# A change to a kernel

A Trainium2 kernel in raw Bass. Each change is traced through the code before it is run; then its result is given, and at the end why.

## The inputs

From the reference program:

~~~python
D_MODEL = 2048
BATCH = 1
SEQ = 256
DEPTH = 1
CONV_CH = 1024
CONV_K = 31
N_HEADS = 8
QK_NOPE = 128
QK_ROPE = 64
V_HEAD = 128
QK_HEAD = QK_NOPE + QK_ROPE
Q_LORA = 768
KV_LORA = 512
ATTN_CH = N_HEADS * V_HEAD
MIX_WIDTH = CONV_CH + ATTN_CH
IN_COLS = 2 * CONV_CH + Q_LORA + KV_LORA + QK_ROPE
ROPE_THETA = 10000.0
Q_BLOCK = 128
D_FF = ((8 * D_MODEL // 3 + 255) // 256) * 256
EPS = 1e-6
POOL_WIDTH = D_MODEL // 2
POOL_WINDOWS = (2, 4, 8, 16)
POOL_GROUP = POOL_WIDTH // len(POOL_WINDOWS)
LRU_WIDTH = D_MODEL // 2
LRU_HEADS = 8
LRU_HEAD_DIM = LRU_WIDTH // LRU_HEADS
CONV_WIDTH = 4
LRU_C = 8.0
MIX_WIDTH_2 = POOL_WIDTH + LRU_WIDTH
IN_PROJ_WIDTH = POOL_WIDTH + 2 * LRU_WIDTH
PEER_HEADS = 8
PEER_N_KEYS = 128
PEER_N_EXPERTS = PEER_N_KEYS * PEER_N_KEYS
PEER_D_KEY = 256
PEER_HALF = PEER_D_KEY // 2
PEER_TOPK = 16
PEER_CHUNK = 128
_drawn_inputs = setup_inputs
def setup_inputs(seed=0):
    out = dict(first_inputs(seed))
    for name, value in second_inputs(seed + 1).items():
        if name != "x":
            out[name + "_2"] = value
    return out
def setup_inputs(seed=0):
    import zlib
    import numpy as np
    out = dict(_drawn_inputs(seed))
    spreads = {}
    factors = {'conv_ln_b': 3.154,
     'norm1_g_2': 3.928,
     'pool_b_2': 7.617,
     'pool_scale_2': 18.987,
     'conv_b_2': 12.506,
     'gate_a_b_2': 64.0,
     'gate_x_b_2': 50.406,
     'norm2_g_2': 30.272,
     'norm_f_g_2': 7.851}
    for name, (base, spread) in spreads.items():
        noise = np.random.default_rng([zlib.crc32(name.encode()), seed]).standard_normal(out[name].shape)
        drawn = base * np.exp(spread * noise) if base else spread * noise
        out[name] = __import__('jax').numpy.asarray(drawn.astype(out[name].dtype))
    for name, factor in factors.items():
        out[name] = (out[name] * factor).astype(out[name].dtype)
    return out
~~~

## The kernel

This version passes the check below. Parts that the changes do not touch are left out, as marked.

~~~python
from contextlib import ExitStack
import numpy as np
import concourse.bass as bass
from concourse import mybir
ALU = mybir.AluOpType
ACT = mybir.ActivationFunctionType
AX = mybir.AxisListType
F32 = mybir.dt.float32
F32R = mybir.dt.float32r
I32 = mybir.dt.int32
U32 = mybir.dt.uint32
P = 128
S = 256
TT = S // P
D = 2048
DT = D // P
CONV_CH = 1024
CT = CONV_CH // P
CONV_K = 31
HEADS = 8
NOPE, ROPE, VH = 128, 64, 128
QK = NOPE + ROPE
QLT = 768 // P
KVT = 512 // P
DFF = 5632
FT = DFF // P
EPS = 1e-6
# ... lines 28 to 34 left out
PH = 8
NKEY = 128
# ... lines 37 to 57 left out
ROW_AT = {what: j for j, what in enumerate(ROW_ORDER)}
# ... lines 59 to 61 left out
    before, uses, count, plan = {}, {}, {}, []
# ... lines 63 to 72 left out
        before[b] = (user, count[user])
    return plan
ROW_PLAN = row_buffers()
RING = 4
UNIT = 2048
KU = 8
CG = 256
HCH = 16
CHUNKS = [(c, min(HCH, FT - c)) for c in range(0, FT, HCH)]
def unit_plan():
    seq = [("in1", 26, True), ("kraw", 1, False), ("ukv", HEADS // 2, False), ("uq", HEADS, False), ("out1", 16, True)]
# ... lines 84 to 96 stand in the diff
            else:
                n_plain += 1
# ... lines 99 to 111 stand in the diff
    (("norm1_g_2", 16), ("pool_b_2", 8), ("pool_scale_2", 8), ("conv_b_2", 8), ("gate_a_b_2", 8), ("gate_x_b_2", 8),
     ("lru_lambda_2", 8), ("norm2_g_2", 16), ("conv_w_2", LCONV * 8)),
    (("conv_w_lo", 16 * CT),),
    (("conv_w_hi", (CONV_K - 16) * CT),),
)
def param_columns():
    at, col = {}, 0
    for tile in PARAM_TILES:
        for name, rows in tile:
            at[name] = col
            col += rows
# ... lines 123 to 129 stand in the diff
        base = -(-nc.sbuf_base // 64) * 64
        place = {}
        at = base
        for name, words in (("raw", RING * UNIT), ("whi", 4 * 1024), ("wlo", 4 * 1024), ("xhi", DT * S), ("xlo", DT * S),
                            ("res", DT * S), ("tmp", DT * S), ("mix", DT * S), ("arena", 10240), ("rest", 4736), ("spare", 960)):
            place[name] = at
            at += words * 4
        def sb(name, region, start, shape, dt=F32):
            return nc.alloc_sbuf_tensor_at(name, shape, dt, offset=place[region] + 4 * start)
        raw = sb("raw", "raw", 0, [P, RING, UNIT])
# ... lines 140 to 142 left out
        xhi, xlo = x_split[:, :, 0, :], x_split[:, :, 1, :]
        res = sb("res", "res", 0, [P, DT, S])
        tmp = sb("tmp", "tmp", 0, [P, DT, S])
        mix = sb("mix", "mix", 0, [P, DT, S])
        r_at = [0]
        def keep(name, shape, dt=F32):
            n = int(np.prod(shape[1:]))
            t = sb(name, "rest", r_at[0], shape, dt)
            r_at[0] += -(-n // 8) * 8
            assert r_at[0] <= 4736
            return t
        par = keep("par", [P, NPARAM])
        ident = keep("ident", [P, P])
        ones = keep("ones", [P, P])
        rotT = keep("rotT", [P, P])
        freq_row = keep("freq_row", [1, P])
        mask = keep("mask", [P, 3, P])
        meansq = keep("meansq", [P, S])
# ... lines 161 to 167 stand in the diff
        expert = keep("expert", [P, SLOTS], I32)
        dots = keep("dots", [P, SLOTS])
        sq_sum_at = r_at[0]
# ... lines 171 to 180 stand in the diff
        kv_lat = sb("kv_lat", "arena", 5872, [P, KVT, S])
        k_raw = sb("k_raw", "arena", 6896, [P, S])
        sig = sb("sig", "arena", 7152, [P, 2, 2, S])
        sq_ln = sb("sq_ln", "arena", 2048, [P, CT, S])
        rot = sb("rot", "arena", 7152, [P, HEADS // 2, S])
        mean_b = sb("mean_b", "arena", 8176, [P, S])
        angle = sb("angle", "arena", 8432, [P, S])
# ... lines 188 to 211 left out
        keysT = sb("keysT", "tmp", 0, [P, 2 * PH, NKEY])
# ... lines 213 to 222 left out
        wq = [sb(f"wq{m}", region, start, [P, KU, 2, P]) for m, (region, start) in enumerate(wq_homes)]
        qh = sq_r
        sc = [sb(f"sc{t}", "xhi", t * 2 * PH * NKEY, [P, PH, 2, NKEY]) for t in range(TT)]
# ... lines 226 to 235 left out
        pl_all = ctx.enter_context(nc.psum_tensor("pl", [P, 2048], F32))
        pg_all = ctx.enter_context(nc.psum_tensor("pg", [P, 2048], F32))
        pl = [pl_all[:, n * 512:(n + 1) * 512] for n in range(4)]
        pg = [pg_all[:, n * 512:(n + 1) * 512] for n in range(4)]
        def parts(pair):
            v = pl_all[:, pair * 1024:(pair + 1) * 1024].rearrange("p (f h s) -> p f h s", f=2, h=2)
# ... lines 242 to 248 stand in the diff
        w_hi = sem("w_hi")
        w_lo = sem("w_lo")
        piece_used = sem("piece_used")
        hi_used = sem("hi_used")
        gained = sem("gained")
        plain_used = sem("plain_used")
# ... lines 255 to 270 stand in the diff
        norm_inv = sem("norm_inv")
        norm_rstd = sem("norm_rstd")
        norm_out = sem("norm_out")
# ... lines 274 to 321 left out
        pool_done = sem("pool_done")
        pool_y = sem("pool_y")
# ... lines 324 to 332 left out
        lru_y = sem("lru_y")
        out2_ready = sem("out2_ready")
# ... lines 335 to 342 stand in the diff
        wq_used = sem("wq_used")
        q0_done = sem("q0_done")
# ... lines 345 to 371 left out
        def landed(unit):
            return 16 * LOADS[unit]
# ... lines 374 to 379 left out
        def col(name, t=0, n=1):
            return par[:, PC[name] + t:PC[name] + t + n]
        def conv_tap(k, c):
            return col("conv_w_lo", k * CT + c) if k < 16 else col("conv_w_hi", (k - 16) * CT + c)
        def plain(unit, *shape):
            n = int(np.prod(shape))
            v = raw[:, unit % RING, 0:n]
# ... lines 387 to 393 stand in the diff
            return UNIT0[name] + 2 * (g - first)
# ... lines 395 to 402 stand in the diff
                split, count = FREE[unit - RING]
                s = w_lo if split else plain_used
                if i is None:
                    sp.wait_ge(s, count)
                else:
                    sp.wait_ge(s, i * step + (count - step))
            def split_unit(unit, src, k=KU):
                dst = raw[:, unit % RING, 0:k * CG].rearrange("p (k c) -> p k c", k=k)
                sp.dma_start(dst, src).then_inc(slot_full[unit % RING], 16)
            def block_of(w, k0, k, cols, c=CG):
                return w[0, k0 * P:(k0 + k) * P, cols:cols + c].rearrange("(k p) c -> p k c", p=P)
            def group(unit, w, cols):
                for half in range(2):
                    slot_free(unit + half)
                    split_unit(unit + half, block_of(w, half * KU, KU, cols))
            def groups(unit, n, parts, halves_first=False):
                for m in range(4):
                    j, half = (m % 2, m // 2) if halves_first else (m // 2, m % 2)
                    w, cols, step, k0, k = parts[j]
                    slot_free(unit + m)
                    split_unit(unit + m, block_of(w, k0 + half * k, k, cols), k)
                with sp.Fori(1, n) as i:
                    for j, (w, cols, step, k0, k) in enumerate(parts):
                        for half in range(2):
                            u = unit + 2 * j + half
# ... lines 428 to 463 stand in the diff
                w = plain(u, QLT // 2, 2 * QK)
                for a in range(2):
                    for at, c, m in ((a * NOPE, 0, NOPE), (2 * NOPE + a * ROPE, NOPE, ROPE)):
                        src = block_of(A["w_uq"], half * QLT // 2, QLT // 2, (2 * n + a) * QK + c, m)
                        sp.dma_start(w[:, :, at:at + m], src).then_inc(slot_full[u % RING], 16)
            groups(UNIT0["out1"], 4, [(A["w_out"], j * CG, 2 * CG, 0, KU) for j in range(2)], True)
            for j, (t0, n) in enumerate(CHUNKS):
                groups(UNIT0[f"gu{j}"], n // 2, [(A[w], t0 * P, CG, 0, KU) for w in ("w_gate", "w_up")], j == 0)
                groups(UNIT0[f"down{j}"], 4, [(A["w_down"], a * CG, 2 * CG, t0, n // 2) for a in range(2)])
# ... lines 473 to 478 left out
            for n, w in enumerate(("gate_a_w_2", "gate_x_w_2")):
                u = UNIT0["gates"] + n
                slot_free(u)
                sp.dma_start(plain(u, 8, P), A[w][0].rearrange("h p c -> p h c")).then_inc(slot_full[u % RING], 16)
            for n in range(8, 12):
                if n == 11:
                    u = UNIT0["pool"]
                    slot_free(u)
# ... lines 487 to 499 stand in the diff
                elif m == 7:
# ... lines 501 to 508 stand in the diff
                for q in range(4):
                    sp.wait_ge(fin_out, 4 * t + q + 1)
                    sp.dma_start(out[0, t * P:(t + 1) * P, q * 512:(q + 1) * 512], acc[:, t, q * 512:(q + 1) * 512])\
                        .then_inc(stored, 16)
            sp.wait_ge(stored, 4 * 16 * TT)
        @block.gpsimd
        def _(pool):
            steps = [0]
            def link(ins):
                steps[0] += 1
                ins.then_inc(const_step, 1)
                pool.wait_ge(const_step, steps[0])
            nc.gpsimd.memset(ones[:], 1.0).then_inc(const_ready, 1)
            link(nc.gpsimd.memset(ident[:], 0.0))
            nc.gpsimd.affine_select(out=ident[:], in_=ident[:], compare_op=ALU.not_equal, fill=1.0, base=0,
                                    pattern=[[-1, P]], channel_multiplier=1).then_inc(const_ready, 1)
# ... lines 525 to 531 left out
            last.then_inc(const_ready, 1)
# ... lines 533 to 535 left out
            last.then_inc(const_ready, 1)
# ... lines 537 to 539 left out
            nc.gpsimd.affine_select(out=mask[:, 2, :], in_=mask[:, 2, :], compare_op=ALU.is_ge, fill=MASKED,
                                    base=0, pattern=[[-1, P]], channel_multiplier=1).then_inc(const_ready, 1)
# ... lines 542 to 545 left out
            for m, name in enumerate(ADDED):
# ... lines 547 to 550 left out
                pool.wait_ge(norm_sq, n + 2)
# ... lines 552 to 554 left out
                with pool.Fori(1, 3) as i:
                    for j in range(2):
                        pool.wait_ge(norm_sq, i * 2 + (n + j + 1))
                        pool.sem_inc(pool_step, 1)
# ... lines 559 to 561 left out
                        pool.sem_inc(pool_step, 1)
                pool.wait_ge(norm_sq, n + 7)
                a = sq_r[:, 0] if sq is None else two_tiles(sq, 6)
                nc.gpsimd.tensor_tensor(sq_sum[:], sq_sum[:], a, ALU.add).then_inc(sq_added, 1)
            for j, (table, t, n, k) in enumerate(ROW_ORDER):
                b, _, _, before = ROW_PLAN[j]
# ... lines 568 to 579 left out
                nc.gpsimd.indirect_dma_start(row[b][:], None, A["peer_u_2" if table == "u" else "peer_v_2"][0],
                                             bass.IndirectOffsetOnAxis(ap=expert[:, at:at + 1], axis=0))\
                    .then_inc(row_full[b], 16)
# ... lines 583 to 612 stand in the diff
                    pe.wait_ge(norm_inv, n)
                for t in range(t0, t1 or tiles):
                    if t % 4 == 0:
                        pe.wait_ge(norm_sq, sq_count(n, t // 4))
                    last = mm(pnorm, ones[:], sq[:, t, :], start=(t == 0), stop=(t == tiles - 1))
                if (t1 or tiles) == tiles:
                    last.then_inc(norm_sum, 1)
            def wide_total(name):
# ... lines 621 to 626 left out
                pe.wait_ge(norm_sq, sq_count(n, 7))
                mm(pnorm, ones[:], last[:, 0, :], start=False, stop=False)
                mm(pnorm, ones[:], last[:, 1, :], start=False, stop=True).then_inc(norm_sum, 1)
            def squares(name, g):
# ... lines 631 to 633 left out
                pe.wait_ge(norm_sq, sq_count(n, g))
# ... lines 635 to 660 left out
            def group(piece, banks, rest=None, **k):
                half_group(piece, 0, banks, **k)
                if rest:
                    pe.wait_ge(*rest)
                half_group(piece + 2, 1, banks, **k)
            PAIRS = (pl[0:2], pl[2:4])
            def two_groups(piece, arriving, name, apart=True):
                for x in range(KU):
                    if x % 2 == 0:
                        pe.wait_ge(x_lo, SPLITS[arriving] + x // 2 + 1)
# ... lines 671 to 694 left out
                half_group(piece + 6, 1, PAIRS[1], apart=apart)
            def layer(piece, turns, ready, done=0, first=0, **k):
                with pe.Fori(first, turns) as i:
# ... lines 698 to 708 stand in the diff
            norm_total(NI["kv"], tmp[:, 6:10, :])
            pe.wait_ge(in1_ready, 13)
            group(PIECE0["in1"] + 48, PAIRS[0], apart=False)
            u = UNIT0["kraw"]
            pe.wait_ge(slot_full[u % RING], landed(u))
# ... lines 714 to 716 left out
            last.then_inc(plain_used, 1)
            norm_total(NI["q"], tmp)
            def keys_values(n):
                u = UNIT0["ukv"] + n
                pe.wait_ge(slot_full[u % RING], landed(u))
# ... lines 722 to 731 left out
                last.then_inc(plain_used, 1)
            def head_queries(n, half):
                u = UNIT0["uq"] + 2 * n + half
                pe.wait_ge(slot_full[u % RING], landed(u))
# ... lines 736 to 741 left out
                for a in (2, 0, 1):
                    for t in range(QLT // 2):
                        k = half * QLT // 2 + t
                        bank = pg[0][:, 0:S] if a == 2 else pl[n % 2][:, a * S:(a + 1) * S]
# ... lines 746 to 754 left out
            pe.wait_ge(norm_out, tiles_before(NI["kv"] + 1))
# ... lines 756 to 861 left out
            for n in range(2):
                u = UNIT0["gates"] + n
                pe.wait_ge(slot_full[u % RING], landed(u))
# ... lines 865 to 873 left out
            pe.sem_inc(plain_used, 2)
# ... lines 875 to 878 left out
            pe.wait_ge(slot_full[u % RING], landed(u))
            pe.wait_ge(gates_ready, 16)
            w = plain(u, 4, 2, 2 * P)
            for g in range(4):
                pe.wait_ge(pool_d, 2 * (g + 1))
                if g >= 3:
                    pe.wait_ge(pool_y, 2 * (g - 2))
# ... lines 886 to 889 left out
                last.then_inc(pool_done, 1)
            pe.wait_ge(pool_done, 4)
            pe.sem_inc(plain_used, 1)
            pe.wait_ge(in2_ready, 12)
# ... lines 894 to 913 stand in the diff
                for half in halves:
                    if half == 0 and tokens[0] == 0:
                        pe.wait_ge(wq_ready, n + 1)
                    w = wq[2 * n + half]
                    pe.wait_ge(wq_in[2 * n + half], 32 if n else 16)
# ... lines 919 to 939 left out
            def token_rows(t):
                pe.wait_ge(norm_inv, NI["n2"] + 1)
                for m in range(4 * t, 4 * t + 4):
                    f4 = m % 4
# ... lines 944 to 949 left out
                    bank = pg[f4] if t == 0 else pl[3 - m % 2]
# ... lines 951 to 973 left out
            def add_row(t, n, k):
                b, use, at, _ = ROW_PLAN[ROW_AT["v", t, n, k]]
# ... lines 976 to 997 left out
        def _(act):
            activation = nc.scalar.activation
            def copy(o, i):
                return nc.scalar.activation(o, i, ACT.Copy)
            def four(bank):
                return bank[:].rearrange("p (a b) -> p a b", a=4)
            def two(bank):
                return bank[:].rearrange("p (a b) -> p a b", a=2)
            def norm_squares(n, src, sq):
                tiles = NORMS[n][1]
                for t in range(0, tiles, 4):
                    e = min(t + 4, tiles)
                    activation(sq[:, t:e, :], src[:, t:e, :], ACT.Square).then_inc(norm_sq, 1)
            def norm_root(n):
                act.wait_ge(norm_inv, n + 1)
                if n:
                    act.wait_ge(norm_out, tiles_before(n))
                activation(rstd[:], invms[:], ACT.Sqrt).then_inc(norm_rstd, 1)
            def weights_hi(unit, piece, k=KU, i=None, step=0, halves=(0, 1), after=None, parts=(0, 1)):
                for half in halves:
                    u = unit + half
                    act.wait_ge(slot_full[u % RING], landed(u) if i is None else i * (2 * step) + landed(u))
                    w = raw[:, u % RING, 0:k * CG].rearrange("p (k f c) -> p k f c", k=k, f=2)
                    for f in parts:
                        n = piece + 2 * half + f
                        if after:
                            act.wait_ge(hi_used, after)
                        elif n >= 4:
                            act.wait_ge(piece_used, n - 3 if i is None else i * step + (n - 3))
                        copy(whi[:, n % 4, 0:k, :], w[:, :, f, :]).then_inc(w_hi, 1)
            def input_hi(ready, gain, unit, piece, after):
                def square(t):
                    activation(tmp[:, t:t + 2, :], res[:, t:t + 2, :], ACT.Square).then_inc(norm_sq, 1)
                for t in range(0, DT, 2):
# ... lines 1032 to 1035 left out
                    activation(xhi[:, t + 1, :], res[:, t + 1, :], ACT.Copy, scale=col(gain, t + 1)).then_inc(x_hi, 1)
                    if t < 12:
                        square(t)
                weights_hi(unit, piece, halves=(1,), after=after, parts=(0,))
# ... lines 1040 to 1061 stand in the diff
                a, b = PAIRS[g % 2]
                if g < 8:
                    j = g // 2
# ... lines 1065 to 1075 left out
            PAIRS = (pl[0:2], pl[2:4])
            for g in range(1, len(IN1_COLS)):
                weights_hi(UNIT0["in1"] + 2 * g, PIECE0["in1"] + 4 * g)
# ... lines 1079 to 1085 stand in the diff
                if g == 11:
                    act.wait_ge(const_ready, 7)
                    act.wait_ge(trig_arg, 2)
# ... lines 1089 to 1094 left out
            act.wait_ge(plain_used, PLAIN0["kraw"] + 1)
            copy(k_raw[:], pl[2][:, 0:S]).then_inc(in1_ready, 1)
            norm_root(NI["q"])
            for n in range(HEADS // 2):
                act.wait_ge(plain_used, PLAIN0["ukv"] + n + 1)
                copy(k_nope[:, 2 * n:2 * n + 2, :], two(pl[n])).then_inc(kv_ready, 1)
                if n % 2:
                    for a in range(2):
                        copy(v_tok[:, a, n // 2 * 512:(n // 2 + 1) * 512], pg[a][:]).then_inc(kv_ready, 1)
            def queries_out(n):
                act.wait_ge(qpe_done, n + 1)
                copy(q_pe[:, n, :], pg[0][:, 0:S]).then_inc(q_ready, 1)
                act.wait_ge(plain_used, PLAIN0["uq"] + 2 * n + 2)
                copy(q_nope[:, 2 * n:2 * n + 2, :], two(pl[n % 2])).then_inc(q_ready, 1)
            queries_out(0)
            queries_out(1)
            act.wait_ge(centred, CT)
# ... lines 1112 to 1115 left out
            def exponentials(hd):
# ... lines 1117 to 1121 left out
                activation(prob[:, b:b + P], score[:, b:b + P], ACT.Exp, bias=small[:, m:m + 1],
                           accum_out=small[:, m + 2:m + 3]).then_inc(exp_ready, 1)
                activation(prob[:, b + P:b + 3 * P], score[:, b + P:b + 3 * P], ACT.Exp, bias=small[:, m + 1:m + 2],
                           accum_out=small[:, m + 3:m + 4]).then_inc(exp_ready, 1)
# ... lines 1126 to 1147 left out
            act.wait_ge(norm_out, tiles_before(NI["ln"] + 1))
# ... lines 1149 to 1168 left out
            act.wait_ge(norm_out, tiles_before(NI["conv"] + 1))
# ... lines 1170 to 1183 left out
                act.wait_ge(norm_out, tiles_before(NI["attn"]) + t - 6)
# ... lines 1185 to 1277 left out
            for hd in range(8):
# ... lines 1279 to 1281 left out
                activation(l_r[:, hd, :], pg[hd % 3][:, 0:S], ACT.Sigmoid, bias=col("gate_a_b_2", hd)).then_inc(gates_ready, 1)
                activation(l_i[:, hd, :], pg[hd % 3][:, S:2 * S], ACT.Sigmoid, bias=col("gate_x_b_2", hd)).then_inc(gates_ready, 1)
# ... lines 1284 to 1287 left out
            for hd in range(8):
                activation(l_m[:, hd, :], l_r[:, hd, :], ACT.Tanh, scale=small[:, 16 + hd:17 + hd]).then_inc(decay, 1)
            act.wait_ge(decay, 8)
            for hd in range(8):
                activation(l_r[:, hd, :], l_r[:, hd, :], ACT.Exp, scale=small[:, 8 + hd:9 + hd]).then_inc(decay, 1)
            in2_hi(10)
            gelu(9)
            for hd in range(8):
                act.wait_ge(mult_arg, hd + 1)
                activation(l_m[:, hd, :], l_m[:, hd, :], ACT.Sqrt).then_inc(mult_ready, 1)
# ... lines 1298 to 1300 left out
            act.wait_ge(piece_used, PIECE0["out2"])
            for t in range(0, DT, 4):
                act.wait_ge(*((pool_y, t + 4) if t < 8 else (lru_y, t - 4)))
                copy(xhi[:, t:t + 4, :], mix[:, t:t + 4, :]).then_inc(x_hi, 1)
                if t == 0:
                    gelu(11)
            u, pc = UNIT0["out2"], PIECE0["out2"]
            def query_squares(g, i=None):
                act.wait_ge(z_scaled, g + 1 if i is None else i * 2 + (g + 1))
                if g >= 2 or i is not None:
# ... lines 1311 to 1319 stand in the diff
            query_squares(1)
            weights_hi(u + 6, pc + 12)
            query_squares(2)
            with act.Fori(2, 4) as i:
                weights_hi(u, pc, i=i, step=8)
                query_squares(-1, i)
                weights_hi(u + 2, pc + 4, i=i, step=8)
                query_squares(0, i)
# ... lines 1328 to 1336 stand in the diff
                    act.wait_ge(sc_done, n)
                c = slice(tokens[0] * P, (tokens[-1] + 1) * P)
                copy(qh[:, n % 2, :, c], pl[n % 2].rearrange("p (f s) -> p f s", f=2)[:, :, c]).then_inc(ready, 1)
            def score_copy(n, tokens=range(TT)):
                act.wait_ge(sc_done, 1 if n == 0 and tokens[0] == 0 else n + 2)
                bank = four(pl[2 + n % 2])
                for t in tokens:
                    copy(sc[t][:, n], bank[:, 2 * t:2 * t + 2]).then_inc(sc_ready, 1)
            def gate_exp(t, n):
# ... lines 1346 to 1348 left out
                activation(g, g, ACT.Exp, scale=small[:, 56 + t:57 + t]).then_inc(sel_exp, 1)
# ... lines 1350 to 1353 left out
            def weight_matrix(t, n, k):
# ... lines 1355 to 1360 left out
                activation(diag[:, (at - 1) % 4, :], ident[:], ACT.Copy, scale=dots[:, c:c + 1]).then_inc(diag_ready, 1)
            def final_root(t):
                act.wait_ge(fin_inv, t + 1)
                activation(small[:, 36 + t:37 + t], small[:, 34 + t:35 + t], ACT.Sqrt).then_inc(fin_rstd, 1)
# ... lines 1365 to 1367 left out
            copy(small[:, 56:56 + TT], pl[3][:, 0:TT * P].rearrange("p (t c) -> p t c", t=TT)[:, :, 0]).then_inc(rstd_tok, 1)
            for m in range(8):
                act.wait_ge(tok_T, m + 1)
                t, f4 = m // 4, m % 4
# ... lines 1372 to 1409 left out
        def _(dve):
            V = nc.vector
            steps = [0]
            def link(ins):
                steps[0] += 1
                ins.then_inc(dve_step, 1)
                dve.wait_ge(dve_step, steps[0])
# ... lines 1417 to 1422 left out
            def norm_scale(n, d):
                norm_inverse(n, d)
                dve.wait_ge(norm_rstd, n + 1)
            def norm_finish(n, src, gain, dst, d):
                norm_scale(n, d)
                for t in range(NORMS[n][1]):
                    V.scalar_tensor_tensor(dst[:, t, :], src[:, t, :], col(gain, t), rstd[:], ALU.mult, ALU.mult)\
                        .then_inc(norm_out, 1)
            def weights_lo(unit, piece, k=KU, i=None, step=0, between=None, halves=(0, 1), early=False, parts=(0, 1)):
                for half in halves:
                    u = unit + half
                    w = raw[:, u % RING, 0:k * CG].rearrange("p (k f c) -> p k f c", k=k, f=2)
                    for f in parts:
                        n = piece + 2 * half + f
                        dve.wait_ge(w_hi, n + 1 if i is None else i * step + (n + 1))
                        if early:
                            dve.wait_ge(piece_used, n - 3)
                        V.tensor_tensor(wlo[:, n % 4, 0:k, :], w[:, :, f, :], whi[:, n % 4, 0:k, :].bitcast(F32), ALU.subtract)\
                            .then_inc(w_lo, 1)
                        if between:
                            between()
            def input_lo(name, src, tiles=range(0, DT, 4)):
                for t in tiles:
                    dve.wait_ge(x_hi, SPLITS[name] + t // 4 + 1)
                    V.tensor_tensor(xlo[:, t:t + 4, :], src[:, t:t + 4, :], xhi[:, t:t + 4, :].bitcast(F32), ALU.subtract)\
                        .then_inc(x_lo, 1)
# ... lines 1449 to 1453 left out
            a_ = angle[:]
            s_ = sinT[:]
            c_ = cosT[:]
# ... lines 1457 to 1480 stand in the diff
                for k, c in taps[n_taps[0]:n_taps[0] + n]:
                    u = conv_u[:, c, k:k + S]
                    if k == 0:
                        ins = V.tensor_scalar(conv_a[:, c, :], u, conv_tap(0, c), col("conv_b", c), ALU.mult, ALU.add)
                    else:
                        dve.wait_ge(conv_step, n_taps[0] - 1)
                        ins = V.scalar_tensor_tensor(conv_a[:, c, :], u, conv_tap(k, c), conv_a[:, c, :], ALU.mult, ALU.add)
                    ins.then_inc(conv_step, 1)
# ... lines 1489 to 1495 stand in the diff
                link(V.tensor_scalar(s_, s_, MAGIC, None, ALU.add))
                link(V.tensor_scalar(s_, s_, MAGIC, None, ALU.subtract))
# ... lines 1498 to 1517 left out
            V.tensor_tensor(k_pe[:], pg[2][:, S:2 * S], s_, ALU.mult).then_inc(rot_read, 1)
# ... lines 1519 to 1522 left out
            def rope(n):
                dve.wait_ge(rot_done, n + 2)
                V.tensor_tensor(rot[:, n, :], pg[0][:, S:2 * S], s_, ALU.mult).then_inc(rot_read, 1)
# ... lines 1526 to 1604 left out
                        V.scalar_tensor_tensor(mix[:, f, :], mix[:, f, :], col("attn_out_norm", f - 8), rstd[:], ALU.mult, ALU.mult)\
# ... lines 1606 to 1753 left out
            def short_conv(c):
                dve.wait_ge(in2_ready, 2 + c // 2 + 1)
                for k in range(LCONV):
                    src, wk = l_x[:, c, k:k + S], col("conv_w_2", k * 8 + c)
                    if k == 0:
                        ins = V.tensor_scalar(l_xc[:, c, :], src, wk, col("conv_b_2", c), ALU.mult, ALU.add)
# ... lines 1760 to 1804 left out
                    V.tensor_scalar(mix[:, t, :], pg[g % 3][:, f * S:(f + 1) * S], col("pool_b_2", t), col("pool_scale_2", t),
                                    ALU.add, ALU.mult).then_inc(pool_y, 1)
# ... lines 1807 to 1888 left out
            def product(t, n, k):
                b, use, _, _ = ROW_PLAN[ROW_AT["u", t, n, k]]
# ... lines 1891 to 1894 left out
            def sum_row(n, k):
                b, use, count, _ = ROW_PLAN[ROW_AT["v", 1, n, k]]
# ... lines 1897 to 1984 left out
            for q in range(4):
                c = slice(q * 512, (q + 1) * 512)
                dve.wait_ge(last_added, q + 1)
                V.tensor_tensor(acc[:, 1, c], acc[:, 1, c], pl[q], ALU.add).then_inc(y_ready, 1)
            dve.wait_ge(fin_sq, 5)
# ... lines 1990 to 2007 stand in the diff
    build(nc, args, out)
    r = run_bass_kernel_spmd(nc, [arrays], core_ids=[0])
    return r.results[0]["out"]
~~~

## The check

Each version is built for the chip and then run in the instruction-level simulator with its race detector on. The run must end, and the outputs must be finite and agree with the reference within bounds. A version can fail by a data race, a semaphore race, a deadlock, NaN or inf, wrong values, a read of memory that it has not written, or a refusal by the build. The simulator fills memory that was never written with NaN and refuses most reads of bytes that still belong to an earlier tile. The race detector takes semaphore waits and drains, with what follows from them, as order. Queue order serves between TensorE's matmuls and transposes, except in the row-tile case below; on another engine it does not order a compute instruction's write after an earlier compute instruction's read, whatever the distance. It also counts as data races, when nothing orders them, two engines on one PSUM bank and 32-partition quadrant, reads included; two matmuls from different row tiles of one tiling mode into one bank and quadrant; and two Pool instructions in which different Q7 cores both read or both write the same 16 partitions, the cores being counted from each operand's start partition. A wait on an engine's compute instruction covers its earlier compute instructions. Most reads of SBUF or PSUM bytes last written under another tensor's name are refused, padding included.

## Change 1, to the kernel above

~~~diff
--- before.py
+++ after.py
@@ -84,13 +84,13 @@
     for j, (_, n) in enumerate(CHUNKS):
         seq += [(f"gu{j}", 2 * n, True), (f"down{j}", 16, True)]
     seq += [("in2a", 16, True), ("gates", 2, False), ("in2b", 6, True), ("pool", 1, False), ("in2c", 2, True),
-            ("keys", 2, False), ("out2", 16, True)]
+            ("out2", 16, True)]
     unit, piece, plain, free, loads = {}, {}, {}, [], []
     n_piece = n_plain = 0
     for name, n, split in seq:
         unit[name], piece[name], plain[name] = len(free), n_piece, n_plain
         for _ in range(n):
-            loads.append({"kraw": 2, "uq": 4}.get(name, 1) + (loads[-RING] if len(loads) >= RING else 0))
+            loads.append({"uq": 4}.get(name, 1) + (loads[-RING] if len(loads) >= RING else 0))
             if split:
                 n_piece += 2
                 free.append((True, n_piece))
@@ -99,13 +99,14 @@
                 free.append((False, n_plain))
     return unit, piece, plain, free, loads
 UNIT0, PIECE0, PLAIN0, FREE, LOADS = unit_plan()
-NORMS = (("kv", KVT), ("q", QLT), ("ln", CT), ("conv", CT), ("attn", 8), ("post", 16),
+NORMS = (("x", 16), ("kv", KVT), ("q", QLT), ("ln", CT), ("conv", CT), ("attn", 8), ("post", 16),
          ("ffn", 16), ("postf", 16), ("n1", 16), ("n2", 16))
 NI = {name: n for n, (name, _) in enumerate(NORMS)}
 WIDE = ("post", "ffn", "postf", "n1", "n2")
 ADDED = ("post", "postf", "n2")
 LATE = ("ffn", "n1", "n2")
-SPLITS = {"in1": 0, "out1": 4, "ffn": 12, "in2": 20, "out2": 28}
+SPLITS = {"in1": 0, "out1": 8, "ffn": 16, "in2": 24, "out2": 32}
+IN1_COLS = [c for j in range(4) for c in (j * CG, CONV_CH + j * CG)] + [2 * CONV_CH + j * CG for j in (3, 4, 0, 1, 2)]
 PARAM_TILES = (
     (("pre_mix_norm", 16), ("q_norm", 6), ("kv_norm", 4), ("conv_b", 8), ("conv_ln_g", 8), ("conv_ln_b", 8),
      ("conv_out_norm", 8), ("attn_out_norm", 8), ("post_mix_norm", 16), ("pre_ffn_norm", 16), ("post_ffn_norm", 16)),
@@ -123,7 +124,6 @@
     return at, col
 def build(nc, A, out):
     PC, NPARAM = param_columns()
-    n_param_dmas = sum(len(t) for t in PARAM_TILES)
     with ExitStack() as ctx:
         def sem(name):
             return ctx.enter_context(nc.semaphore(name))
@@ -161,7 +161,6 @@
         invms = keep("invms", [P, S])
         rstd = keep("rstd", [P, S])
         small = keep("small", [P, 64])
-        x_stat = keep("x_stat", [P, 6])
         halfpi = keep("halfpi", [P, 1])
         iota16 = keep("iota16", [P, TOPK])
         gate = keep("gate", [P, SLOTS])
@@ -171,10 +170,6 @@
         sq_sum = keep("sq_sum", [P, 2, S])
         sq_r = keep("sq_r", [P, 2, 2, S])
         CPAD = CONV_K - 1
-        prow = sb("prow", "tmp", 0, [P, len(PARAM_TILES), P])
-        xin = sb("xin", "mix", 0, [P, TT, D])
-        xn = sb("xn", "arena", 0, [P, TT, D])
-        xsq = sb("xsq", "xlo", 0, [P, TT, D])
         conv_a = sb("conv_a", "arena", 0, [P, CT, S])
         conv_u = sb("conv_u", "arena", 2048, [P, CT, CPAD + S])
         q_lat = sb("q_lat", "arena", 4336, [P, QLT, S])
@@ -242,7 +237,9 @@
             return v[:, :, 0, :], v[:, :, 1, :]
         z_tok = pg_all
         pnorm = pg[3][:, 0:S]
-        x_in = [sem(f"x_in{t}") for t in range(TT)]
+        x_in = [sem(f"x_in{c}") for c in range(4)]
+        x_gain = sem("x_gain")
+        freq_read = sem("freq_read")
         par_in = sem("par_in")
         pos_in = sem("pos_in")
         slot_full = [sem(f"slot_full{n}") for n in range(RING)]
@@ -255,16 +252,6 @@
         x_hi = sem("x_hi")
         x_lo = sem("x_lo")
         const_ready = sem("const_ready")
-        par_T = sem("par_T")
-        par_ready = sem("par_ready")
-        x_T = sem("x_T")
-        x_sq = sem("x_sq")
-        x_inv = sem("x_inv")
-        x_rstd = sem("x_rstd")
-        x_norm = sem("x_norm")
-        xn_T = sem("xn_T")
-        xn_ready = sem("xn_ready")
-        res_ready = sem("res_ready")
         norm_sq = sem("norm_sq")
         sq_added = sem("sq_added")
         norm_sum = sem("norm_sum")
@@ -335,8 +322,7 @@
         out2_added = sem("out2_added")
         tok_T = sem("tok_T")
         tok_r = sem("tok_r")
-        key_T = sem("key_T")
-        key_ready = sem("key_ready")
+        keys_in = sem("keys_in")
         wq_ready = sem("wq_ready")
         wq_in = [sem(f"wq_in0{m}") for m in range(2)]
         wq_in += [s for s in [sem(f"wq_in{n}") for n in range(1, PH)] for _ in range(2)]
@@ -387,7 +373,6 @@
             if len(shape) == 2:
                 return v.rearrange("p (a b) -> p a b", a=shape[0])
             return v.rearrange("p (a b c) -> p a b c", a=shape[0], b=shape[1])
-        IN1_COLS = [c for j in range(4) for c in (j * CG, CONV_CH + j * CG)] + [2 * CONV_CH + j * CG for j in (3, 4, 0, 1, 2)]
         IN2_COLS = [CONV_CH + j * CG for j in range(4)] + [j * CG for j in range(4)] + [2 * CONV_CH + j * CG for j in range(4)]
         def in2_unit(g):
             name, first = ("in2a", 0) if g < 8 else ("in2b", 8) if g < 11 else ("in2c", 11)
@@ -395,8 +380,10 @@
         block = ctx.enter_context(nc.Block())
         @block.sync
         def _(sp):
-            for t in range(TT):
-                sp.dma_start(xin[:, t, :], A["x"][0, t * P:(t + 1) * P, :]).then_inc(x_in[t], 16)
+            for c in range(4):
+                sp.dma_start(res[:, 4 * c:4 * c + 4, :], A["x"][:, 4 * c:4 * c + 4, :]).then_inc(x_in[c], 16)
+                if c == 1:
+                    sp.dma_start(par[:], A["par"]).then_inc(par_in, 16)
             def slot_free(unit, i=None, step=0):
                 if unit < RING:
                     return
@@ -428,36 +415,11 @@
                             slot_free(u + RING, i, 8)
                             src = w[0, (k0 + half * k) * P:(k0 + (half + 1) * k) * P, bass.ds(i * step + cols, CG)]
                             split_unit(u, src.rearrange("(k p) c -> p k c", p=P), k)
-            for t, tile in enumerate(PARAM_TILES):
-                r = 0
-                for name, rows in tile:
-                    if name == "conv_w_lo":
-                        src = A["conv_w"][0, 0:16, :]
-                    elif name == "conv_w_hi":
-                        src = A["conv_w"][0, 16:CONV_K, :]
-                    else:
-                        src = A[name][0]
-                        if len(src.shape) == 1:
-                            src = src.rearrange("(a n) -> a n", a=1)
-                    flat = src.rearrange("a n -> (a n)").rearrange("(r c) -> r c", c=P)
-                    sp.dma_start(prow[r:r + rows, t, :], flat).then_inc(par_in, 16)
-                    r += rows
-            for n in range(2):
-                group(UNIT0["in1"] + 2 * n, A["w_in"], IN1_COLS[n])
-            sp.dma_start(angle[:].bitcast(I32), A["positions"].broadcast_to([P, S])).then_inc(pos_in, 16)
-            for n in range(2, len(IN1_COLS)):
-                group(UNIT0["in1"] + 2 * n, A["w_in"], IN1_COLS[n])
-            u = UNIT0["kraw"]
-            slot_free(u)
-            c = 2 * CONV_CH + (QLT + KVT) * P
-            for a in range(2):
-                sp.dma_start(plain(u, DT, 2, ROPE)[:, :, a, :], block_of(A["w_in"], 0, DT, c, ROPE))\
-                    .then_inc(slot_full[u % RING], 16)
-            for n in range(HEADS // 2):
-                u = UNIT0["ukv"] + n
-                c = 2 * (NOPE + VH)
+            for u in range(UNIT0["kraw"] + 1):
                 slot_free(u)
-                sp.dma_start(plain(u, KVT, c), block_of(A["w_ukv"], 0, KVT, n * c, c)).then_inc(slot_full[u % RING], 16)
+                sp.dma_start(raw[:, u % RING, :], A["w_in"][u]).then_inc(slot_full[u % RING], 16)
+                if u == 3:
+                    sp.dma_start(angle[:].bitcast(I32), A["positions"].broadcast_to([P, S])).then_inc(pos_in, 16)
             for m in range(HEADS):
                 u, n, half = UNIT0["uq"] + m, m // 2, m % 2
                 slot_free(u)
@@ -487,13 +449,11 @@
                     sp.dma_start(plain(u, 4, 2, 2 * P), A["pool_w_2"][0].rearrange("g (k p) c -> p g k c", p=P))\
                         .then_inc(slot_full[u % RING], 16)
                 group(in2_unit(n), A["w_in_2"], IN2_COLS[n])
-            for n, w in enumerate(("peer_keys1_2", "peer_keys2_2")):
-                u = UNIT0["keys"] + n
-                slot_free(u)
-                sp.dma_start(plain(u, PH, P), A[w][0].rearrange("h p c -> p h c")).then_inc(slot_full[u % RING], 16)
             groups(UNIT0["out2"], 4, [(A["w_out_2"], j * CG, 2 * CG, 0, KU) for j in range(2)])
             sp.wait_ge(lru_y, 8)
             sp.dma_start(gain_d[:], A["norm2_g_2"].broadcast_to([P, D])).then_inc(zgain_in, 16)
+            sp.wait_ge(pool_done, 4)
+            sp.dma_start(keysT[:], A["peer_keys_2"]).then_inc(keys_in, 16)
             for m in (4, 5, 6, 0, 1, 2, 3, 7, 8, 9, 10, 12, 14):
                 if m < 4:
                     slot_free(W0 + m)
@@ -501,8 +461,7 @@
                     sp.wait_ge(piece_used, PIECE0["out2"] + 32)
                 elif m >= 10:
                     sp.wait_ge(wq_used, m // 2 - 4)
-                sp.dma_start(wq[m][:].rearrange("p k f c -> p k (f c)"),
-                             block_of(A["peer_wq_2"], m % 2 * KU, KU, m // 2 * CG)).then_inc(wq_in[m], 16)
+                sp.dma_start(wq[m][:].rearrange("p k f c -> p (k f c)"), A["peer_wq_2"][m]).then_inc(wq_in[m], 16)
             sp.wait_ge(z_ready, TT)
             sp.dma_start(gain_d[:], A["norm_f_g_2"].rearrange("(a n) -> a n", a=1).broadcast_to([P, D])).then_inc(gain_in, 16)
             for t in range(TT):
@@ -583,30 +542,6 @@
         @block.tensor
         def _(pe):
             mm = nc.tensor.matmul
-            pe.wait_ge(const_ready, 2)
-            def x_tiles(src, t, f4, bank):
-                for f in range(4):
-                    c = (f4 * 4 + f) * P
-                    last = nc.tensor.transpose(bank[:, f * P:(f + 1) * P], src[:, t, c:c + P], ident[:])
-                return last
-            for n in range(8):
-                t, f4 = n // 4, n % 4
-                pe.wait_ge(x_in[t], 16)
-                if n >= 3:
-                    pe.wait_ge(res_ready, n - 2)
-                x_tiles(xin, t, f4, pg[n % 3]).then_inc(x_T, 1)
-            pe.wait_ge(par_in, 16 * n_param_dmas)
-            for t, tile in enumerate(PARAM_TILES):
-                rows = sum(r for _, r in tile)
-                c = PC[tile[0][0]]
-                last = nc.tensor.transpose(pl[0][:, c:c + rows], prow[0:rows, t, :], ident[0:rows, 0:rows])
-            last.then_inc(par_T, 1)
-            for n in range(8):
-                t, f4 = n // 4, n % 4
-                pe.wait_ge(x_norm, t + 1)
-                if n >= 3:
-                    pe.wait_ge(xn_ready, n - 2)
-                x_tiles(xn, t, f4, pl[1 + n % 3]).then_inc(xn_T, 1)
             def norm_total(n, sq, t0=0, t1=None):
                 tiles = NORMS[n][1]
                 if n:
@@ -698,11 +633,11 @@
                     for j in range(2):
                         pe.wait_ge(ready, i * 2 + (done + j + 1))
                         group(piece + 4 * j, PAIRS[j], i=i, step=8, **k)
-            pe.wait_ge(par_ready, 1)
-            pe.wait_ge(xn_ready, 8)
+            pe.wait_ge(const_ready, 2)
+            norm_total(NI["x"], tmp)
             for j in range(2):
                 pe.wait_ge(in1_ready, j + 1)
-                group(PIECE0["in1"] + 4 * j, PAIRS[j], arriving="in1", apart=False)
+                group(PIECE0["in1"] + 4 * j, PAIRS[j], arriving="in1", step_of=2, apart=False)
             pe.wait_ge(const_ready, 4)
             mm(pg[0][:, 0:1], freq_row[0:1, :], ones[0:1, 0:1], start=True, stop=True).then_inc(freq_done, 1)
             layer(PIECE0["in1"], 6, in1_ready, first=1, apart=False)
@@ -894,20 +829,11 @@
             group(PIECE0["in2b"] + 12, PAIRS[1], apart=False)
             pe.wait_ge(out2_ready, 1)
             half_group(PIECE0["out2"], 0, PAIRS[0], arriving="out2")
-            pe.wait_ge(pool_y, 8)
-            for n in range(4):
-                u = UNIT0["keys"] + n // 2
-                pe.wait_ge(slot_full[u % RING], landed(u))
-                for f in range(4):
-                    last = nc.tensor.transpose(pg[n][:, f * P:(f + 1) * P], plain(u, PH, P)[:, n % 2 * 4 + f, :], ident[:])
-                last.then_inc(key_T, 1)
-            pe.wait_ge(key_T, 4)
-            pe.sem_inc(plain_used, 2)
             half_group(PIECE0["out2"] + 2, 1, PAIRS[0], arriving="out2")
             pe.wait_ge(out2_ready, 2)
             group(PIECE0["out2"] + 4, PAIRS[1])
             layer(PIECE0["out2"], 4, out2_ready, first=1)
-            pe.wait_ge(key_ready, 4)
+            pe.wait_ge(keys_in, 16)
             pe.wait_ge(z_scaled, 8)
             def queries(n, halves=(0, 1), tokens=range(TT), done=wq_used):
                 bank, cols, width = pl[n % 2], tokens[0] * P, len(tokens) * P
@@ -1040,22 +966,17 @@
                 square(12)
                 square(14)
                 weights_hi(unit, piece, halves=(1,), after=after, parts=(1,))
-            for t in range(TT):
-                act.wait_ge(x_in[t], 16)
-                activation(xsq[:, t, :], xin[:, t, :], ACT.Square, accum_out=x_stat[:, t:t + 1]).then_inc(x_sq, 1)
-                for f4 in range(4):
-                    n = 4 * t + f4
-                    act.wait_ge(x_T, n + 1)
-                    copy(res[:, f4 * 4:f4 * 4 + 4, t * P:(t + 1) * P], four(pg[n % 3])).then_inc(res_ready, 1)
-                    if f4 == 1:
-                        act.wait_ge(x_inv, t + 1)
-                        activation(x_stat[:, 4 + t:5 + t], x_stat[:, 2 + t:3 + t], ACT.Sqrt).then_inc(x_rstd, 1)
-            act.wait_ge(par_T, 1)
-            copy(par[:], pl[0][:, 0:NPARAM]).then_inc(par_ready, 1)
-            weights_hi(UNIT0["in1"], PIECE0["in1"], halves=(0,))
-            for t in range(0, DT, 4):
-                act.wait_ge(xn_ready, 4 + t // 4 + 1)
-                copy(xhi[:, t:t + 4, :], mix[:, t:t + 4, :]).then_inc(x_hi, 1)
+            for c in range(4):
+                act.wait_ge(x_in[c], 16)
+                activation(tmp[:, 4 * c:4 * c + 4, :], res[:, 4 * c:4 * c + 4, :], ACT.Square).then_inc(norm_sq, 1)
+            act.wait_ge(par_in, 16)
+            weights_hi(UNIT0["in1"], PIECE0["in1"], halves=(0,), parts=(0,))
+            norm_root(NI["x"])
+            for t in range(0, DT, 2):
+                act.wait_ge(norm_out, t + 2)
+                copy(xhi[:, t:t + 2, :], mix[:, t:t + 2, :]).then_inc(x_hi, 1)
+                if t == 6:
+                    weights_hi(UNIT0["in1"], PIECE0["in1"], halves=(0,), parts=(1,))
             weights_hi(UNIT0["in1"], PIECE0["in1"], halves=(1,))
             def in1_out(g):
                 act.wait_ge(piece_used, PIECE0["in1"] + 4 * (g + 1))
@@ -1079,7 +1000,7 @@
                 in1_out(g - 1)
                 if g == 2:
                     act.wait_ge(freq_done, 1)
-                    copy(small[:, 32:33], pg[0][:, 0:1]).then_inc(par_ready, 1)
+                    copy(small[:, 32:33], pg[0][:, 0:1]).then_inc(freq_read, 1)
                 if g == 10:
                     act.wait_ge(in1_ready, 12)
                     norm_squares(NI["kv"], kv_lat, tmp[:, 6:10, :])
@@ -1311,9 +1232,6 @@
                     k = 6 * ADDED.index("n2") + g - 2
                     act.wait_ge(sq_added, max(k, 6 * ADDED.index("n2") + 1) if i is None else i * 2 + k)
                 activation(sq_r[:, g % 2], two_tiles(res, g, i), ACT.Square).then_inc(norm_sq, 1)
-            for n in range(4):
-                act.wait_ge(key_T, n + 1)
-                copy(keysT[:, 4 * n:4 * n + 4, :], four(pg[n])).then_inc(key_ready, 1)
             weights_hi(u + 2, pc + 4)
             query_squares(0)
             weights_hi(u + 4, pc + 8)
@@ -1328,9 +1246,7 @@
             query_squares(7)
             norm_root(NI["n2"])
             def late_query_weights(m):
-                nc.scalar.dma_start(wq[m][:].rearrange("p k f c -> p k (f c)"),
-                                    A["peer_wq_2"][0, m % 2 * KU * P:(m % 2 + 1) * KU * P, m // 2 * CG:(m // 2 + 1) * CG]
-                                    .rearrange("(k p) c -> p k c", p=P)).then_inc(wq_in[m], 16)
+                nc.scalar.dma_start(wq[m][:].rearrange("p k f c -> p (k f c)"), A["peer_wq_2"][m]).then_inc(wq_in[m], 16)
             def query_copy(n, tokens=range(TT), done=wq_used, ready=wq_ready):
                 act.wait_ge(done, 1 if done is q0_done else n + 1)
                 if n >= 2:
@@ -1457,24 +1373,26 @@
             for s, n in ((out2_ready, 2), (wq_ready, 2), (in2_ready, 2), (down_ready, 2), (in1_ready, 2), (out1_ready, 2),
                          (gate_scaled, 1), (mul_ready, 1), (hid_lo, 1)):
                 dve.sem_inc(s, n)
-            for t in range(TT):
-                dve.wait_ge(x_sq, t + 1)
-                link(V.tensor_scalar(x_stat[:, 2 + t:3 + t], x_stat[:, t:t + 1], 1.0 / D, EPS, ALU.mult, ALU.add))
-                V.reciprocal(x_stat[:, 2 + t:3 + t], x_stat[:, 2 + t:3 + t]).then_inc(x_inv, 1)
-                dve.wait_ge(x_rstd, t + 1)
-                V.tensor_scalar(xn[:, t, :], xin[:, t, :], x_stat[:, 4 + t:5 + t], None, ALU.mult).then_inc(x_norm, 1)
-            dve.wait_ge(par_ready, 1)
-            dve.wait_ge(x_T, 8)
-            dve.wait_ge(x_norm, TT)
-            for n in range(8):
-                t, f4 = n // 4, n % 4
-                dve.wait_ge(xn_T, n + 1)
-                V.tensor_tensor(mix[:, f4 * 4:f4 * 4 + 4, t * P:(t + 1) * P], pl[1 + n % 3][:].rearrange("p (a b) -> p a b", a=4),
-                                col("pre_mix_norm", f4 * 4, 4).unsqueeze(2).broadcast_to([P, 4, P]), ALU.mult).then_inc(xn_ready, 1)
             V.memset(conv_u[:, :, 0:CPAD], 0.0)
-            for half in range(2):
-                input_lo("in1", mix, range(8 * half, 8 * half + 8, 4))
-                weights_lo(UNIT0["in1"], PIECE0["in1"], halves=(half,))
+            dve.wait_ge(par_in, 16)
+            for c in range(4):
+                f = slice(4 * c, 4 * c + 4)
+                dve.wait_ge(x_in[c], 16)
+                V.tensor_tensor(mix[:, f, :], res[:, f, :], col("pre_mix_norm", 4 * c, 4).unsqueeze(2).broadcast_to([P, 4, S]), ALU.mult)\
+                    .then_inc(x_gain, 1)
+            norm_scale(NI["x"], D)
+            dve.wait_ge(x_gain, 4)
+            for t in range(0, DT + 2, 2):
+                if t < DT:
+                    V.tensor_tensor(mix[:, t:t + 2, :], mix[:, t:t + 2, :], rstd[:].unsqueeze(1).broadcast_to([P, 2, S]), ALU.mult)\
+                        .then_inc(norm_out, 2)
+                if t:
+                    f = slice(t - 2, t)
+                    dve.wait_ge(x_hi, SPLITS["in1"] + t // 2)
+                    V.tensor_tensor(xlo[:, f, :], mix[:, f, :], xhi[:, f, :].bitcast(F32), ALU.subtract).then_inc(x_lo, 1)
+                if t in (8, 12):
+                    weights_lo(UNIT0["in1"], PIECE0["in1"], halves=(0,), parts=(t // 4 - 2,))
+            weights_lo(UNIT0["in1"], PIECE0["in1"], halves=(1,))
             taps = []
             n_taps = [0]
             def add_taps(n):
@@ -1489,7 +1407,7 @@
                     n_taps[0] += 1
             def trig():
                 dve.wait_ge(pos_in, 16)
-                dve.wait_ge(par_ready, 2)
+                dve.wait_ge(freq_read, 1)
                 link(V.tensor_copy(c_, a_.bitcast(I32)))
                 link(V.tensor_scalar(a_, c_, small[:, 32:33], None, ALU.mult))
                 link(V.tensor_scalar(s_, a_, 1.0 / TURN, None, ALU.mult))
@@ -1990,18 +1908,33 @@
             link(V.tensor_reduce(small[:, 33:34], small[:, 40:44], AX.X, ALU.add))
             final_scale(1)
             final_rows(1)
-_INS = ['x', 'positions', 'pre_mix_norm', 'w_in', 'q_norm', 'w_uq', 'kv_norm', 'w_ukv', 'conv_w', 'conv_b', 'conv_ln_g',
-        'conv_ln_b', 'conv_out_norm', 'attn_out_norm', 'w_out', 'post_mix_norm', 'pre_ffn_norm', 'w_gate', 'w_up',
-        'w_down', 'post_ffn_norm', 'norm1_g_2', 'w_in_2', 'pool_w_2', 'pool_b_2', 'pool_scale_2', 'conv_w_2',
-        'conv_b_2', 'gate_a_w_2', 'gate_a_b_2', 'gate_x_w_2', 'gate_x_b_2', 'lru_lambda_2', 'w_out_2', 'norm2_g_2',
-        'peer_wq_2', 'peer_keys1_2', 'peer_keys2_2', 'peer_u_2', 'peer_v_2', 'norm_f_g_2']
+_INS = ['x', 'positions', 'par', 'w_in', 'w_uq', 'w_ukv', 'w_out', 'w_gate', 'w_up', 'w_down', 'w_in_2', 'pool_w_2',
+        'gate_a_w_2', 'gate_x_w_2', 'w_out_2', 'norm2_g_2', 'peer_wq_2', 'peer_keys_2', 'peer_u_2', 'peer_v_2',
+        'norm_f_g_2']
+def laid_out(inputs):
+    a = {name: np.asarray(v) for name, v in inputs.items()}
+    def block(w, k0, k, c, width):
+        return w[k0 * P:(k0 + k) * P, c:c + width].reshape(k, P, width).transpose(1, 0, 2)
+    a["x"] = a["x"][0].T.reshape(DT, P, S).transpose(1, 0, 2)
+    a["conv_w_lo"], a["conv_w_hi"] = a["conv_w"][:, 0:16], a["conv_w"][:, 16:CONV_K]
+    a["par"] = np.concatenate([a[name][0].reshape(rows, P).T for tile in PARAM_TILES for name, rows in tile], 1)
+    w = a["w_in"][0]
+    units = [block(w, half * KU, KU, c, CG).reshape(P, UNIT) for c in IN1_COLS for half in range(2)]
+    k = block(w, 0, DT, 2 * CONV_CH + (QLT + KVT) * P, ROPE)
+    units.append(np.concatenate([k, k], 2).reshape(P, UNIT))
+    a["w_in"] = np.stack(units)
+    w = a["peer_wq_2"][0]
+    a["peer_wq_2"] = np.stack([block(w, m % 2 * KU, KU, m // 2 * CG, CG).reshape(P, UNIT) for m in range(2 * PH)])
+    a["peer_keys_2"] = np.concatenate([a[name][0].transpose(2, 0, 1) for name in ("peer_keys1_2", "peer_keys2_2")], 1)
+    return a
 def kernel(**inputs):
     import concourse.bacc as bacc
     from concourse.bass_utils import run_bass_kernel_spmd
     nc = bacc.Bacc("TRN2", target_bir_lowering=False, num_devices=1)
     arrays, args = {}, {}
+    laid = laid_out(inputs)
     for name in _INS:
-        a = np.ascontiguousarray(inputs[name])
+        a = np.ascontiguousarray(laid[name])
         arrays[f"in_{name}"] = a
         args[name] = nc.dram_tensor(f"in_{name}", a.shape, mybir.dt.from_np(a.dtype), kind="ExternalInput").ap()
     out = nc.dram_tensor("out", (1, S, D), F32, kind="ExternalOutput").ap()
~~~

### Trace

1. Hunks in order.
- Plan: unit list loses `keys`; `kraw` now counts one load, `uq` four; `ukv` stays with `HEADS // 2` = 4 units.
- NORMS gains `("x", 16)` at index 0; SPLITS shift by 4 from `out1` on; IN1_COLS moves to module level.
- `n_param_dmas`, `x_stat`, `prow`, `xin`, `xn`, `xsq` go.
- Semaphores: `x_in` becomes four, `x_gain`, `freq_read`, `keys_in` arrive; `par_T`, `x_T`, `xn_ready`, `key_T` and others go.
- Sync: x to `res`, `par` straight in; parameter rows gone; a new loop over units 0 to `kraw`; key tables go straight to `keysT`; `wq` takes packed blocks.
- Tensor: x, parameter and key transposes go; `norm_total(NI["x"], tmp)` arrives, using bank pg[3].
- Scalar: squares into `tmp`, `norm_root(NI["x"])`, `xhi` by pairs of tiles; key copies go.
- Vector: gain into `mix`, times `rstd`, `xlo` by pairs, weight halves interleaved.
- Host: `laid_out`, new `_INS`, still naming `w_ukv`.

2. Host layout. x is `[S, D]`, transposed, reshaped to (16, 128, 256), then to [128, 16, 256], which matches `A["x"][:, 4 * c:4 * c + 4, :]` into `res`. A `w_in` unit is [128, 8, 256] flattened to 2048, the `"p (k c)"` order of `split_unit`. IN1_COLS has 8 + 5 = 13 entries, so 26 units, plus `kraw` as [128, 16, 128] = 2048. That gives 27 units, and `range(UNIT0["kraw"] + 1)` is 0..26. All shapes agree.

3. Normalisation start: can it block? Scalar makes four `norm_sq` increments after `x_in[0..3]`. Tensor waits `const_ready` 2 and then the squares, and with n = 0 skips the `norm_inv` wait. Vector waits `par_in` 16, writes `mix` four times, and calls `norm_scale(NI["x"], D)`. Scalar meanwhile copies weight piece 0 and waits `norm_inv` 1 in `norm_root`. Tensor needs neither of them beyond the squares, so there is no cycle. The body of `norm_inverse` is left out.

4. The pair loop on Vector. At t=0, `mix[:, 0:2]` is scaled and `norm_out` is 2. At t=2, `norm_out` is 4, and the wait is `x_hi` 1, met by Scalar's t=0 copy after `norm_out` 2. At t=8, the wait is `x_hi` 4 (Scalar's t=6 copy, which needs `norm_out` 8), then `weights_lo` part 0 needs `w_hi` 1, already given. At t=12, part 1 needs `w_hi` 2, given by Scalar right after its t=6 copy. At t=16 there is no scaling; `x_hi` 8 serves tiles 14 and 15. The last half needs `w_hi` 3 and 4, which Scalar gives after its loop. Eight increments match SPLITS `out1` = 8. The scaling's same-engine reread of what the gain wrote in `mix` is covered by `dve.wait_ge(x_gain, 4)`, and the `xlo` subtraction's reread of the scaled `mix` by the `x_hi` wait, since Scalar's copy had waited for `norm_out`. This closes.

5. `norm_out` rises by 2 on each of eight instructions, 16 in all. Index 1, `kv`, then starts at 16 if `tiles_before` sums the tile counts; its body is left out. The Trainium skill's overview gives compute semaphores a step of 1, while the code already steps by 2 with `sem_inc`; nothing printed shows a refusal of `then_inc(norm_out, 2)`. A doubt remains, of small weight.

6. Later overwrites. `norm_squares(NI["kv"], kv_lat, tmp[:, 6:10, :])` rewrites `tmp`, which Tensor read for x; Scalar passed `norm_inv` 1 first, and that follows `norm_sum`. `rstd` is rewritten only after `norm_out` reaches `tiles_before(1)`. Both close.

7. The sync unit loop against what it replaced. The new body is `sp.dma_start(raw[:, u % RING, :], A["w_in"][u])` for u = 0..26. The removed block held three things: the `in1` groups, `kraw`, and also
`sp.dma_start(plain(u, KVT, c), block_of(A["w_ukv"], 0, KVT, n * c, c))` for the four `ukv` units. The new text goes from u = 26 straight to `for m in range(HEADS):`, whose first unit is `UNIT0["uq"]`. Are the `ukv` units loaded anywhere else?

8. Numbers. UNIT0 is `in1` 0, `kraw` 26, `ukv` 27..30, `uq` 31..38, because `("ukv", HEADS // 2, False)` remains in the list. The sync stream's left-out stretch after this point stands past the `down` groups, so program order puts it after the `uq` loop. The other unchanged code has no reason to load these units, since the removed line was the passing kernel's loader and LOADS counts exactly one load per `ukv` unit.

9. Consumer. `keys_values(n)` does `u = UNIT0["ukv"] + n` and `pe.wait_ge(slot_full[u % RING], landed(u))`. For n = 0, u = 27 and the slot is 3. Slot 3 is used by units 3, 7, 11, 15, 19, 23 and 27, so LOADS[27] = 7 and the wait is 112. Loads made are units 3, 7, 11, 15, 19, 23: six times 16 = 96.

10. Could a `uq` load lift slot 3 to 112? The next load into slot 3 is unit 31, m = 0. `slot_free(31)` takes FREE[27] = (False, 2), since `kraw` is plain count 1 and the first `ukv` unit count 2. So sync waits `plain_used` 2. Tensor gives 1 after `kraw`, and the second only at the end of `keys_values(0)`, at `last.then_inc(plain_used, 1)`. Tensor waits for sync and sync for Tensor; the printed increments of `plain_used` are all on Tensor. The cycle holds on every schedule.

11. Is the point reached? Units 0..26 need `w_lo` counts only, from pieces that Vector splits in order; `kraw` (slot 2) needs unit 22's pieces. Its load gives slot 2 seven loads, units 2..26 by fours, matching its LOADS of 7. Tensor therefore uses `kraw` and goes on to the keys.

12. Remaining places. The `keysT` DMA follows `lru_y` 8 and `pool_done` 4; it fills half of `tmp`, and what `tmp` holds then stands in left-out lines. Tensor waits `keys_in` 16. `wq` blocks match [128, 2048]. The parameter order in `par` follows PARAM_TILES, as `param_columns` does. `step_of=2` goes to `half_group`, whose signature is left out. None of these precedes the hang in simulated time except `step_of`, which would matter only if the argument were unknown.

13. Ranking. The lost `w_ukv` loads are certain: Tensor stays at `slot_full[3]` ≥ 112 with 96 there, and sync at `plain_used` ≥ 2 with 1 there. The step of 2 on `norm_out` and the unseen tenants of `tmp` are only possible faults. The forecast is that the run stops with engines waiting on each other for ever.

Verdict before the run: it deadlocks (chance of passing: 3 in 100).

### Result

The version deadlocked.

~~~text
DeadlockException: Deadlock detected!
simulate(): machine quiescent with 55 timeline(s) still parked — deadlock:
  core 0 I-11314: parked on SemWait { wait: SyncWait { sync_type: semaphore, id: 138, ant_name: Some("rot_done"), wait_mode: sem_ge_imm, wait_value: Some(1), wait_reg: None }, receive_overhead_ns: 7 }
  core 0 I-210: parked on SemWait { wait: SyncWait { sync_type: semaphore, id: 117, ant_name: Some("plain_used"), wait_mode: sem_ge_imm, wait_value: Some(2), wait_reg: None }, receive_overhead_ns: 0 }
  core 0 I-3615: parked on SemWait { wait: SyncWait { sync_type: semaphore, id: 111, ant_name: Some("slot_full3"), wait_mode: sem_ge_imm, wait_value: Some(112), wait_reg: None }, receive_overhead_ns: 29 }
[cut]
~~~

## Trying a fix

Steps 7 to 10 found this fault: I-3615 is the wait on slot_full3 for 112 in keys_values(0), and I-210 is the plain_used 2 wait before unit 31. The repair must load units 27 to 30 between kraw and uq.

~~~diff
--- before.py
+++ after.py
@@ -421,4 +421,9 @@
                 if u == 3:
                     sp.dma_start(angle[:].bitcast(I32), A["positions"].broadcast_to([P, S])).then_inc(pos_in, 16)
+            for n in range(HEADS // 2):
+                u = UNIT0["ukv"] + n
+                c = 2 * (NOPE + VH)
+                slot_free(u)
+                sp.dma_start(plain(u, KVT, c), block_of(A["w_ukv"], 0, KVT, n * c, c)).then_inc(slot_full[u % RING], 16)
             for m in range(HEADS):
                 u, n, half = UNIT0["uq"] + m, m // 2, m % 2
~~~

Unit 27 brings slot 3 to 7 × 16 = 112, and units 28 to 30 give the other slots the one load each that LOADS counts. Unit 31 then waits for a use that can happen. w_ukv is still passed unpacked, as block_of expects, and each unit fills 4 × 512 = 2048 words. The remaining risk is what the hang hid: the keysT load into tmp, whose earlier users stand in left-out lines, and the step of 2 on norm_out. Chance of passing: 82 in 100.

The patched version passed the check.

The run confirms the patch: the four `ukv` loads stand again between `kraw` and `uq`, and the check ends with right values (the patched version was not run on a chip). It cures the fault and adds no order that the kernel before the change lacked. `w_ukv` stays unpacked on the host, while the packed `w_in` units and the rest of the change are kept. The printed code shows no other place to mend.

## Why change 1 failed

The rule comes from the code: `landed` and `slot_free` take their counts from the plan, so every unit in the plan needs its load issued, in slot order, before its consumer can go on. Before the change, the `ukv` loop stood between the `kraw` and `uq` loads and kept that match. By the same code a chip would hang too, its semaphores never reaching these values (not run).

The trace in hindsight. Steps 7 to 10 decided it, and the unit, load and wait counts of steps 8 to 10 hold when recounted. Step 7 is wrong that the removed block held three things: it also held the parameter row loads, which the one `par` load replaces, and the positions load, which the new loop keeps at `u == 3`. One clause of step 12 is false: it puts only `step_of` before the hang, yet `par`, which it also names, is read at the start in `col("pre_mix_norm", 4 * c, 4)`. The verdict did not rest on it. Step 5's doubt about `then_inc(norm_out, 2)` and step 12's doubts about `step_of=2` and the tenants of `tmp` are settled for the simulator: the patched version keeps all three and passes. Steps 3, 5 and 12 rested in part on left-out lines, namely the bodies of `norm_inverse` and `tiles_before`, the `half_group` signature and what `tmp` holds. The verdict assumed only that left-out lines hold no other load of the `ukv` units and no other increment of `plain_used` that comes before the hang, and the two parked waits bear that out.

To carry over. When a load loop in a ring-buffered kernel is rewritten to cover a range of units, list every unit group the removed text loaded and check that each group still in the plan has a loader before its consumer's wait.
